# A change to a kernel

A Trainium2 kernel in raw Bass. Each change is traced through the code before it is run; then its result is given, and at the end why.

## The inputs

From the reference program:

~~~python
D_MODEL = 1024
BATCH = 1
SEQ = 1024
DEPTH = 2
DEC_BATCH = 8
DEC_SEQ = 8
PAST_LEN = 1024
PAGE_SIZE = 128
N_A = (DEPTH + 1) // 2
N_C = DEPTH // 2
HD = 64
H_A = (D_MODEL // 2) // HD
KVH = 2
HPG = H_A // KVH
L_CMP = 32
L_SEL = 64
N_SEL = 8
WINDOW = 512
ROPE_THETA = 10000.0
Q_BLOCK = 128
FORCE_BONUS = 1.0e4
NEG_INF = -1.0e30
TINY = 1.0e-30
C_B = D_MODEL // 2
CONV_W = 31
D_C = D_MODEL
POOL_WINDOWS = (2, 4, 8, 16)
N_POOL_GROUPS = 4
G_C = D_C // N_POOL_GROUPS
POOL_HIST = max(POOL_WINDOWS) - 1
D_FF = int(math.ceil(8 * D_MODEL / 3 / 256)) * 256
ALPHA = (2 * DEPTH) ** 0.25
BETA = (8 * DEPTH) ** -0.25
Q_COLS = H_A * HD
KV_COLS = KVH * HD
GATE_COLS = 3 * H_A
IN_A = Q_COLS + 6 * KV_COLS + GATE_COLS + 2 * C_B
OUT_A = Q_COLS + C_B
kernel_name = 'nsa_conformer_pool_deepnorm_step'
~~~

The reference program's inputs, by name, type and shape:

~~~text
x_prompt: float32 [1, 1024, 1024]
x_sample: float32 [8, 8, 1024]
cache_kv: float32 [1, 80, 128, 4, 2, 64]
state_win: float32 [1, 8, 512, 2, 2, 64]
state_conv: float32 [1, 8, 30, 512]
state_pool: float32 [1, 8, 15, 1024]
page_table: int32 [8, 8]
w_in_a: float32 [1, 1024, 2328]
w_cmp_k: float32 [1, 32, 64, 64]
pe_cmp_k: float32 [1, 32, 64]
w_cmp_v: float32 [1, 32, 64, 64]
pe_cmp_v: float32 [1, 32, 64]
conv_w: float32 [1, 31, 512]
conv_b: float32 [1, 512]
conv_ln_g: float32 [1, 512]
conv_ln_b: float32 [1, 512]
w_out_a: float32 [1, 1024, 1024]
w_in_c: float32 [1, 1024, 1024]
w_grp_c: float32 [1, 4, 256, 256]
scale_c: float32 [1, 1024]
w_out_c: float32 [1, 1024, 1024]
ln1_g: float32 [2, 1024]
ln1_b: float32 [2, 1024]
ln2_g: float32 [2, 1024]
ln2_b: float32 [2, 1024]
w1: float32 [2, 1024, 2816]
w3: float32 [2, 1024, 2816]
w2: float32 [2, 2816, 1024]
~~~

## The kernel

This version passes the check below. Parts that the changes do not touch are left out, as marked.

~~~python
from contextlib import ExitStack
import concourse.bass as bass
from concourse import mybir
F32 = mybir.dt.float32
F32R = mybir.dt.float32r
I32 = mybir.dt.int32
ACT = mybir.ActivationFunctionType
ALU = mybir.AluOpType
AX = mybir.AxisListType
P = 128
D = 1024
KT = D // P
NP_TOK = 1024
SB, SS = 8, 8
T = NP_TOK + SB * SS
CH = 364
NCH = 3
TP = CH * NCH
LAST = NP_TOK - 2 * CH
# ... lines 20 to 27 left out
FG = FT // 2
NB = 32
PAGES = 8
JOB = 32
# ... lines 32 to 35 left out
EPS = 1e-5
SCALE = HD ** -0.5
ALPHA = 4 ** 0.25
TAKEN = -3.0e38
W_HIST = 512
PH = 15
PUP = PH + NP_TOK
PUS = PH + SS
PUW = PUP + SB * PUS
# ... lines 45 to 47 left out
N_IN = len(IN_ORDER)
N_FFN = 3 * FT
AT_IN, AT_OUT = 0, N_IN
AT_F0 = AT_OUT + KT
AT_INC = AT_F0 + N_FFN
AT_GRP = AT_INC + KT
AT_OUTC = AT_GRP + 2
# ... lines 55 to 63 left out
PR_SC = PR_CN + 4
PR_LN = PR_SC + 8
PR_N = PR_LN + 64
# ... lines 67 to 77 left out
def build(nc, xT, wst, params, consts, att_c, smp_c, cosT, sinT, pe_t, cw_k, cw_v, hist_c, hist_p, invc,
# ... lines 79 to 81 left out
    def place(name, shape, dt, at):
        return nc.alloc_sbuf_tensor_at(name, shape, dt, offset=at)
    def size(*dims):
        n = 4
        for d in dims:
            n *= d
        return -(-n // 32) * 32
    def region(n):
        at = base[0]
        base[0] += n
        return at
    r_x = region(2 * size(KT, TP))
    r_y = region(size(KT, TP))
# ... lines 95 to 101 stand in the diff
    Y = place("Y", [P, KT, TP], F32, r_y)
    XRAW = place("XRAW", [P, KT, TP], F32, r_y)
    RAW = place("RAW", [P, RING, 1024], F32, r_w)
    WH = place("WH", [P, RING, 1024], F32R, r_w + size(RING, 1024))
    WL = place("WL", [P, RING, 1024], F32R, r_w + 2 * size(RING, 1024))
    CST = place("CST", [P, 3, P], F32, r_c)
    PR = place("PR", [P, PR_N], F32, r_c + size(3 * P))
    ident, ones_d, ones_c = CST[:, 0, :], CST[:, 1, :], CST[:, 2, :]
# ... lines 110 to 165 left out
    ST = scratch("ST", [P, 288])
# ... lines 167 to 169 left out
    def ffn_t(name, shape, dt=F32):
        t = place(name, shape, dt, f[0])
        f[0] += size(*shape[1:])
        return t
# ... lines 174 to 190 stand in the diff
    with ctx:
        PS = ctx.enter_context(nc.psum_tensor("PS", [P, 8, 512], F32))
        def sem(name):
            return ctx.enter_context(nc.semaphore(name))
# ... lines 195 to 197 left out
        w_free = sem("w_free")
# ... lines 199 to 202 left out
        full = {s: sem(f"full_{s}") for s in ("in", "out", "f0", "inc", "grp", "outc", "f1")}
        free = {s: sem(f"free_{s}") for s in ("in", "out", "inc", "grp", "outc")}
        set_free = {s: [sem(f"set_free_{s}_{q}") for q in range(2)] for s in ("f0", "f1")}
# ... lines 206 to 213 left out
        dv = sem("dv")
# ... lines 215 to 234 left out
        s_pv, s_mixed, s_outT, s_ms = sem("s_pv"), sem("s_mixed"), sem("s_outT"), sem("s_ms")
        ms_hi = sem("ms_hi")
        ln_in, ln_mean, ln_cent, ln_sq = sem("ln_in"), sem("ln_mean"), sem("ln_cent"), sem("ln_sq")
# ... lines 238 to 243 stand in the diff
        q_hi, q_lo = sem("q_hi"), sem("q_lo")
        cv_hi, cv_lo = sem("cv_hi"), sem("cv_lo")
        p_t0, p_t1, p_c0, p_c1 = sem("p_t0"), sem("p_t1"), sem("p_c0"), sem("p_c1")
        p_pv, p_mixed = sem("p_pv"), sem("p_mixed")
        p_ot, p_ohi, p_olo = sem("p_ot"), sem("p_ohi"), sem("p_olo")
        silu_done = [sem("silu_done0"), sem("silu_done1")]
        ht_done = [sem("ht_done0"), sem("ht_done1")]
        hh_done = [sem("hh_done0"), sem("hh_done1")]
        hl_done = [sem("hl_done0"), sem("hl_done1")]
        y_full = [sem("y_full0"), sem("y_full1")]
        y_free = [sem("y_free0"), sem("y_free1")]
        x_again = sem("x_again")
        up_zero, up_in, d_done, dh_done, dl_done, zh_done, zl_done = (
            sem("up_zero"), sem("up_in"), sem("d_done"), sem("dh_done"), sem("dl_done"), sem("zh_done"), sem("zl_done"))
        hp_loaded = sem("hp_loaded")
        inv_loaded = sem("inv_loaded")
        stored = sem("stored")
# ... lines 261 to 281 left out
        GU = 1 + 2 * R
        SPLITS = [(QT[:, r, :], QH[:, r, :], QL[:, r, :]) for r in range(R)] + \
# ... lines 284 to 302 left out
        def page_loads(eng, job, part):
            n, b = JOB // 2, job % 2
            for i0 in range(0, n, BATCH):
                at = JOB * b + n * part + i0
# ... lines 307 to 322 left out
        def _(sp):
# ... lines 324 to 357 left out
            for bb in range(2):
                for g in range(G):
                    for r in range(R):
                        at = 32 * (2 * bb + g) + r * SS
# ... lines 362 to 366 left out
            def sample_pages(gi):
                b2 = gi % 2
                for i0 in range(0, 2 * PAGES, BATCH):
                    at = 2 * PAGES * gi + i0
# ... lines 371 to 401 left out
        def _(pe):
            pe.sem_inc(w_free, RING)
            used = [0]
            def passes(out, w, x, start, stop):
                mm = pe.matmul(out, w[0], x[0], start=start, stop=False)
                if used[0]:
                    mm.then_inc(w_free, used[0])
# ... lines 409 to 413 left out
            def tile(n, s, bank_set, st, col=0, ks=range(KT), release=True, x_wait=False):
                pe.wait_ge(w_split, n + (1 + RING))
                for c in range(NCH):
                    for q, k in enumerate(ks):
                        if x_wait and c == 0:
                            pe.wait_ge(x_split, k + 1)
                        mm = passes(PS[:, 3 * bank_set + c, 0:CH], weight(s, col + q * P),
                                    (XH[:, k, c * CH:(c + 1) * CH], XL[:, k, c * CH:(c + 1) * CH]),
                                    q == 0, q == len(ks) - 1)
                mm.then_inc(full[st], 1)
                if release:
                    used[0] += 1
# ... lines 426 to 443 stand in the diff
                    done = 2
                else:
                    pe.wait_ge(free[st], 1)
                    tile(n0, n0 % RING, 0, st, x_wait=(st == "in"))
                    done = 1
                loops = (count - done) // 6
                if loops > 1:
                    first_of = done
                    with pe.Fori(0, loops) as it:
                        for j in range(6):
                            one(it * 6 + (first_of + j), (n0 + first_of + j) % RING, first_of + j)
# ... lines 455 to 460 stand in the diff
                    mm = pe.matmul(PS[:, c, 0:CH], ones, src[:, k, c * CH:(c + 1) * CH], start=(k == 0), stop=(k == nk - 1))
                    if k == 0 and used[0]:
                        mm.then_inc(w_free, used[0])
                        used[0] = 0
                mm.then_inc(ln_mean, 1)
            def var(sq, ones, nk, b, c):
                pe.wait_ge(ln_sq, b + c + 1)
                for k in range(nk):
                    mm = pe.matmul(PS[:, 3 + c, 0:CH], ones, sq[:, k, :], start=(k == 0), stop=(k == nk - 1))
                mm.then_inc(ln_var, 1)
# ... lines 471 to 473 left out
                for c in range(NCH):
                    var(SQC, ones_c, CT, 0, c)
            def wide_mean(L, c):
# ... lines 477 to 490 stand in the diff
            project("in", AT_IN, N_IN)
            pe.wait_ge(c_loaded, 5 * 16)
# ... lines 493 to 496 left out
            pe.wait_ge(free["in"], 2 + N_IN)
# ... lines 498 to 532 left out
            for gi in range(4):
                b2 = gi % 2
                def pairs():
                    for bb in range(2):
                        for g in range(G):
                            j = 2 * bb + g
                            at = NP_TOK + (2 * gi + bb) * SS
# ... lines 540 to 605 left out
            def scores(n):
# ... lines 607 to 615 left out
                else:
                    q = [t[feat, r, i * P:(i + 1) * P] for t in (QH, QL)]
                    keys = [t[kind == "win"] for t in (KH, KL)]
                    for h in range(-(-nk // 4)):
                        w = min(4, nk - 4 * h) * P
                        at = (k0 + 4 * h) * P
# ... lines 622 to 685 left out
            values(len(units) - 1)
            turn_out(QT_N - 1, len(units))
# ... lines 688 to 694 stand in the diff
                    tile(n, s, bank_set, st)
                def second(n, s, it, last=False):
                    pe.wait_ge(w_split, n + (2 + RING))
                    for q in range(2):
                        pe.wait_ge(hl_done[q], it + layer * FG)
                    order = [(m, c) for c in range(NCH) for m in range(KT)] if last else \
                        [(m, c) for m in range(KT) for c in range(NCH)]
                    for e, (m, c) in enumerate(order):
                        if last and e == KT + 2:
# ... lines 704 to 710 stand in the diff
                                        (HH[:, q, c * CH:(c + 1) * CH], HL[:, q, c * CH:(c + 1) * CH]),
                                        q == 0, q == 1)
                        mm.then_inc(y_full[e % 2], 1)
                    used[0] += 2
                for q in range(2):
                    pe.wait_ge(set_free[st][q], 1)
                two_tiles(st, n0, 2 * layer + 1)
                for q in range(2, 4):
                    hidden(n0 + q, (n0 + q) % RING, q % 2, q // 2)
                with pe.Fori(1, FG) as it:
                    at = 6 * it - 2
                    for q in range(2):
                        hidden(at + (n0 + q), (n0 + 4 + q) % RING, q, it * 2)
                    second(at + (n0 + 2), (n0 + 6) % RING, it)
                    for q in range(2):
# ... lines 726 to 733 stand in the diff
                n, g = AT_GRP + e // 2, POOL_ORDER[2 * e] // 2
                pe.wait_ge(dl_done, 2 * e + 2)
                for m in range(2):
                    pe.wait_ge(free["grp"], 2 * e + m + 1)
# ... lines 738 to 746 stand in the diff
            for s in free.values():
                act.sem_inc(s, 2)
            for s in set_free.values():
                act.sem_inc(s[0], 1)
            def banks(s):
                return PS[:, 3 * s:3 * s + 3, 0:CH]
            def chunks(ap):
                return ap.rearrange("p (c t) -> p c t", c=NCH)
            for s in range(RING):
                act.dma_start(RAW[:, s, :], wst[s]).then_inc(raw_loaded[s], 16)
            for k in range(KT):
                act.wait_ge(x_loaded[k], 16)
                act.activation(XH[:, k, :], XRAW[:, k, :], ACT.Copy).then_inc(x_hi, 1)
            rots = sgs = 0
            act.wait_ge(hist_loaded, 16 * CT)
            for n, name in enumerate(IN_ORDER):
                src = banks(n % 2)
                act.wait_ge(full["in"], n + 1)
# ... lines 765 to 852 left out
            def split_high(n):
                src, hi, _ = SPLITS[n]
                act.activation(hi, src, ACT.Copy).then_inc(q_hi, 1)
            def conv_norm():
# ... lines 857 to 860 left out
                for c in range(NCH):
                    act.wait_ge(ln_cent, c + 1)
                    if c:
                        act.wait_ge(ln_var, c)
                    act.activation(SQC[:, :, :], CA[:, :, c * CH:(c + 1) * CH], ACT.Square).then_inc(ln_sq, 1)
                    split_high(R + c)
# ... lines 867 to 912 stand in the diff
            def exps(n):
                i, g, kind, r, k0, nk = units[n]
                act.wait_ge(p_masked, n + 1)
                at = 208 + 8 * (n // GU % 2) + 4 * (kind == "sel") + r
                act.activation(PB[:, n % 2, 0:nk * P], PB[:, n % 2, 0:nk * P], ACT.Exp, bias=ST[:, 224 + n % 2:225 + n % 2],
                               scale=-1.0, accum_out=ST[:, at:at + 1]).then_inc(p_exp, 1)
            def cmp_exps(n):
                act.wait_ge(p_cin, n // GU + 1)
                act.activation(ST[:, 0:P], ST[:, 0:P], ACT.Exp, scale=SCALE).then_inc(p_cexp, 1)
            def second_half(n):
                if units[n][5] > first[n]:
# ... lines 924 to 926 left out
                    act.activation(PTB[:, n % 2, first[n] * P:units[n][5] * P], PS[:, 5, 0:(units[n][5] - first[n]) * P],
                                   ACT.Copy).then_inc(p_c1, 1)
            def out_high(i):
                act.wait_ge(p_ot, i + 1)
                act.activation(XH[:, 0:4, i * P:(i + 1) * P], PS[:, 5, :].rearrange("p (r q) -> p r q", r=R), ACT.Copy).then_inc(p_ohi, 1)
# ... lines 932 to 941 left out
            for c in range(CT):
                act.activation(CA[:, c, :], CA[:, c, :], ACT.Silu).then_inc(cv_act, 1)
            act.wait_ge(cv_act, CT)
            act.wait_ge(p_pv, len(units))
# ... lines 946 to 991 stand in the diff
                act.activation(XH[:, m, 0:NP_TOK], UP[:, m, PH:PUP], ACT.Copy).then_inc(dh_done, 1)
                act.activation(XH[:, m, NP_TOK:T].rearrange("p (b s) -> p b s", b=SB),
                               UP[:, m, PUP:].rearrange("p (b u) -> p b u", b=SB)[:, :, PH:], ACT.Copy).then_inc(dh_done, 1)
# ... lines 995 to 1007 stand in the diff
            chain = [0]
            def link(ins):
                chain[0] += 1
                ins.then_inc(dv, 1)
                dve.wait_ge(dv, chain[0])
            def banks(s):
                return PS[:, 3 * s:3 * s + 3, 0:CH]
            def chunks(ap):
                return ap.rearrange("p (c t) -> p c t", c=NCH)
            for s in set_free.values():
                dve.sem_inc(s[1], 1)
            dve.memset(UE[:, :, 0:CW - 1], 0.0).then_inc(ue_zeroed, 1)
            for k in range(KT):
                dve.wait_ge(x_hi, k + 1)
                dve.tensor_tensor(XL[:, k, :], XRAW[:, k, :], XHf[:, k, :], ALU.subtract).then_inc(x_split, 1)
# ... lines 1023 to 1087 left out
            for kind in range(2):
                bias = ST[:, 250 + kind:251 + kind]
# ... lines 1090 to 1102 left out
            for gi in range(4):
# ... lines 1104 to 1146 left out
                for g in range(G):
                    for bb in range(2):
                        at = (2 * gi + bb) * SS
# ... lines 1150 to 1152 left out
            def centre(x, nk, b, c):
                dve.wait_ge(ln_mean, b + c + 1)
                mean = PS[:, c:c + 1, 0:CH].to_broadcast([P, nk, CH])
                dve.tensor_tensor(x, x, mean, ALU.subtract).then_inc(ln_cent, 1)
            def conv_norm():
                for c in range(NCH):
                    centre(CA[:, :, c * CH:(c + 1) * CH], CT, 0, c)
                for n, (src, hi, lo) in enumerate(SPLITS):
                    dve.wait_ge(q_hi, n + 1)
                    dve.tensor_tensor(lo, src, hi.bitcast(F32), ALU.subtract).then_inc(q_lo, 1)
                for c in range(NCH):
                    dve.wait_ge(ln_var, c + 1)
                    dve.tensor_scalar(RSC[:, c, :], PS[:, 3 + c, 0:CH], EPS, None, ALU.add).then_inc(ln_ve, 1)
                dve.wait_ge(ln_cent, NCH)
            def conv_scale(step):
                c, part = step // CONV_STEPS, step % CONV_STEPS
                x = CA[:, :, c * CH:(c + 1) * CH]
                if part == 0:
                    dve.wait_ge(ln_sqrt, c + 1)
                    link(dve.reciprocal(RSC[:, c, :], RSC[:, c, :]))
                elif part == 1:
                    link(dve.tensor_tensor(x, x, RSC[:, c:c + 1, :].to_broadcast([P, CT, CH]), ALU.mult))
                else:
                    for k in range(CT):
                        dve.tensor_scalar(x[:, k, :], x[:, k, :], PR[:, PR_CG + k:PR_CG + k + 1], PR[:, PR_CN + k:PR_CN + k + 1],
                                          ALU.mult, ALU.add).then_inc(dv, 1)
# ... lines 1179 to 1220 stand in the diff
            dve.wait_ge(ms_hi, 1)
            link(dve.tensor_tensor(XL[:, 0:4, NP_TOK:T], MS[:, :, :], XHf[:, 0:4, NP_TOK:T], ALU.subtract))
            link(dve.memset(XH[:, 0:4, T:TP].bitcast(F32), 0.0))
            link(dve.memset(XL[:, 0:4, T:TP].bitcast(F32), 0.0))
            def cmp_probs(n):
# ... lines 1226 to 1233 left out
                dve.tensor_tensor(sc, PS[:, b, 0:P].rearrange("p (r n) -> p r n", r=R),
                                  cma[:, None, :].to_broadcast([P, R, NB]), ALU.add).then_inc(p_masked, 1)
                dve.wait_ge(p_masked, n + 1)
                link(dve.tensor_reduce(ST[:, 128:132], sc, AX.X, ALU.max))
                dve.tensor_tensor(sc, sc, ST[:, 128:132, None].to_broadcast([P, R, NB]), ALU.subtract).then_inc(p_cin, 1)
# ... lines 1239 to 1327 left out
            for c in range(CT):
                dve.wait_ge(cv_hi, c + 1)
                dve.tensor_tensor(XL[:, 4 + c, :], CA[:, c, :], XHf[:, 4 + c, :], ALU.subtract).then_inc(cv_lo, 1)
            out_low(QT_N - 1)
            def residual(st, ln):
# ... lines 1333 to 1352 stand in the diff
                    order = [(m, c) for c in range(NCH) for m in range(KT)] if last else \
                        [(m, c) for m in range(KT) for c in range(NCH)]
# ... lines 1355 to 1362 stand in the diff
                        if first_time:
                            ins = dve.scalar_tensor_tensor(out=y, in0=y, scalar=ALPHA, in1=acc, op0=ALU.mult, op1=ALU.add)
                        else:
                            ins = dve.tensor_tensor(y, y, acc, ALU.add)
                        ins.then_inc(y_free[e % 2], 1)
                        if last and m == KT - 1:
# ... lines 1369 to 1383 stand in the diff
                    dve.wait_ge(y_free[1], it * 12 + (1 - 12 + 12 * pairs_done[0]))
                    step(it, False)
                for q in range(2):
                    dve.wait_ge(y_free[q], 1 + 12 * (FG - 1 + pairs_done[0]))
                L = 2 * (pairs_done[0] // FG) + 2
                sums(FG, False, last=True)
                pairs_done[0] += FG
            for q in range(2):
# ... lines 1392 to 1407 stand in the diff
                    lo = 2 * w - 1
                    link(dve.tensor_tensor(dst[:, lo:], src[:, lo:], src[:, lo - w:PUW - w], ALU.add))
                    src, w = dst, 2 * w
                link(dve.tensor_tensor(src[:, PH:PH + 16], src[:, PH:PH + 16], INV[:, group, :], ALU.mult))
                for lo, hi in ((PH, PUP), (PUP + PH, PUW)):
                    dve.scalar_tensor_tensor(out=UP[:, m, lo:hi], in0=src[:, lo:hi], scalar=1.0 / w, in1=UP[:, m, lo:hi],
                                             op0=ALU.mult, op1=ALU.subtract).then_inc(d_done, 1)
                dve.wait_ge(d_done, 2 * e + 2)
            for e, m in enumerate(POOL_ORDER):
                dve.wait_ge(dh_done, 2 * e + 2)
                link(dve.tensor_tensor(XL[:, m, 0:NP_TOK], UP[:, m, PH:PUP], XHf[:, m, 0:NP_TOK], ALU.subtract))
                dve.tensor_tensor(XL[:, m, NP_TOK:T].rearrange("p (b s) -> p b s", b=SB),
                                  UP[:, m, PUP:].rearrange("p (b u) -> p b u", b=SB)[:, :, PH:],
                                  XHf[:, m, NP_TOK:T].rearrange("p (b s) -> p b s", b=SB), ALU.subtract).then_inc(dl_done, 1)
            for e, m in enumerate(POOL_ORDER):
                dve.wait_ge(zh_done, e + 1)
                dve.scalar_tensor_tensor(out=chunks(XL[:, m, :]), in0=banks(e % 2), scalar=PR[:, PR_SC + m:PR_SC + m + 1],
# ... lines 1425 to 1435 stand in the diff
    c = {}
    eye = np.eye(P, dtype=f)
    c["consts"] = np.stack([eye, np.full((P, P), 1.0 / D, f), np.full((P, P), 1.0 / (CT * P), f)], 1)
# ... lines 1439 to 1460 left out
    pair, tok = q // 32, q % SS
# ... lines 1462 to 1563 left out
~~~

## The check

Each version is built for the chip and then run in the instruction-level simulator with its race detector on. The run must end, and the outputs must be finite and agree with the reference within bounds. A version can fail by a data race, a semaphore race, a deadlock, NaN or inf, wrong values, a read of memory that it has not written, or a refusal by the build. The simulator fills memory that was never written with NaN and refuses most reads of bytes that still belong to an earlier tile.

## Change 1, to the kernel above

~~~diff
--- before.py
+++ after.py
@@ -95,7 +95,7 @@
     r_w = region(3 * size(RING, 1024))
     r_c = region(size(3 * P) + size(PR_N))
     r_f = base[0]
-    end = nc.sbuf_usable_end
+    end = nc.sbuf_usable_end // 32 * 32
     XH = place("XH", [P, KT, TP], F32R, r_x)
     XL = place("XL", [P, KT, TP], F32R, r_x + size(KT, TP))
     XHf, XLf = XH[:, :, :].bitcast(F32), XL[:, :, :].bitcast(F32)
@@ -174,17 +174,21 @@
     HH = ffn_t("HH", [P, 2, TP], F32R)
     HL = ffn_t("HL", [P, 2, TP], F32R)
     HHf = HH[:, :, :].bitcast(F32)
+    A1 = ffn_t("A1", [P, TP])
+    A3 = ffn_t("A3", [P, TP])
     SL = ffn_t("SL", [P, TP])
     HT = ffn_t("HT", [P, 2, TP])
     SQ = ffn_t("SQ", [P, KT, CH])
-    RS = ffn_t("RS", [P, 2, CH])
-    assert f[0] <= end
+    assert f[0] <= end - size(NCH, CH) - size(KT)
+    RS = place("RS", [P, NCH, CH], F32, end - size(NCH, CH) - size(KT))
+    CB = place("CB", [P, KT], F32, end - size(KT))
+    SQU = place("SQU", [P, KT, CH], F32, end - size(NCH, CH) - size(KT) - size(KT, CH))
     UP = place("UP", [P, KT, PUW], F32, r_f)
     s_at = r_f + size(KT, PUW)
     SUM = place("SUM", [P, 2, PUW], F32, s_at)
-    POUT = place("POUT", [P, KT, 9, PH], F32, s_at + size(2, PUW))
-    INV = place("INV", [P, 4, 16], F32, s_at + size(2, PUW) + size(KT, 9, PH))
-    assert s_at + size(2, PUW) + size(KT, 9, PH) + 256 <= end
+    INV = place("INV", [P, 4, 16], F32, s_at + size(2, PUW))
+    POUT = place("POUT", [P, KT, 9, PH], F32, s_at + size(2, PUW) + 256)
+    assert s_at + size(2, PUW) + size(KT, 9, PH) + 256 <= end - size(NCH, CH) - size(KT)
     SQC = place("SQC", [P, CT, CH], F32, pb_at)
     RSC = place("RSC", [P, NCH, CH], F32, r_t + 3 * size(TP))
     gsc = nc.dram_tensor("gate_bounce", (SB * SS, 24), F32, kind="Internal").ap()
@@ -238,6 +242,10 @@
         ln_var, ln_ve, ln_sqrt, ln_norm, ln_hi, ln_x = (sem("ln_var"), sem("ln_ve"), sem("ln_sqrt"), sem("ln_norm"),
                                                  sem("ln_hi"), sem("ln_x"))
         cv_act = sem("cv_act")
+        res_done, wn_cent, rs_done, pad_ones = sem("res_done"), sem("wn_cent"), sem("rs_done"), sem("pad_ones")
+        pool_stored = sem("pool_stored")
+        cb_done, up_scaled = sem("cb_done"), sem("up_scaled")
+        a1_done, a3_done = [sem("a1_done0"), sem("a1_done1")], sem("a3_done")
         wn_scaled, wn_hi, wn_lo, wn_y = sem("wn_scaled"), sem("wn_hi"), sem("wn_lo"), sem("wn_y")
         p_scores, p_masked, p_exp = sem("p_scores"), sem("p_masked"), sem("p_exp")
         p_cin, p_cexp, p_cpc = sem("p_cin"), sem("p_cexp"), sem("p_cpc")
@@ -426,18 +434,24 @@
             def two_tiles(st, n0, L):
                 pe.wait_ge(w_split, n0 + 2 + RING)
                 for c in range(NCH):
-                    pe.wait_ge(wn_lo, KT * (NCH * (L - 1) + c + 1))
+                    pe.wait_ge(wn_lo, (KT * NCH + 1) * (L - 1) + KT * (c + 1) + (c == NCH - 1))
                     for q in range(2):
                         for k in range(KT):
                             mm = passes(PS[:, 3 * q + c, 0:CH], weight((n0 + q) % RING, k * P),
                                         (XH[:, k, c * CH:(c + 1) * CH], XL[:, k, c * CH:(c + 1) * CH]), k == 0, k == KT - 1)
                         if c == NCH - 1:
                             mm.then_inc(full[st], 1)
+                            if q == 0:
+                                late_var(L, c)
+                    if c < NCH - 1:
+                        late_var(L, c)
                 used[0] += 2
-            def project(st, n0, count, after_norm=None):
+            def project(st, n0, count, after_norm=None, mean_of=None):
                 def one(n, s, q):
                     pe.wait_ge(free[st], n + 1)
                     tile(n0 + n, s, q % 2, st)
+                    if mean_of:
+                        early_mean(mean_of, n - 1)
                 if after_norm:
                     pe.wait_ge(free[st], 2)
                     two_tiles(st, n0, after_norm)
@@ -455,6 +469,33 @@
                     done += 6 * loops
                 for n in range(done, count):
                     one(n, (n0 + n) % RING, n)
+                if mean_of:
+                    early_mean(mean_of, count - 1)
+                    late_mean(mean_of)
+            def early_mean(L, m):
+                pe.wait_ge(res_done, KT * (L // 2) + m + 1)
+                for c in range(2):
+                    mm = pe.matmul(PS[:, 6 + c, 0:CH], ones_d, Y[:, m, c * CH:(c + 1) * CH], start=(m == 0), stop=(m == KT - 1))
+                    if used[0] and m < KT - 1:
+                        mm.then_inc(w_free, used[0])
+                        used[0] = 0
+                    if m == KT - 1:
+                        mm.then_inc(ln_mean, 1)
+            def late_mean(L):
+                for k in range(KT):
+                    mm = pe.matmul(PS[:, 2, 0:CH], ones_d, Y[:, k, 2 * CH:3 * CH], start=(k == 0), stop=(k == KT - 1))
+                    if k == 0 and used[0]:
+                        mm.then_inc(w_free, used[0])
+                        used[0] = 0
+                mm.then_inc(ln_mean, 1)
+            def late_var(L, c):
+                pe.wait_ge(ln_sq, NCH * L + c + 1)
+                if c == 2:
+                    pe.wait_ge(ln_ve, NCH * L + 1)
+                sq = SQU if L == 2 else SQ
+                for k in range(KT):
+                    mm = pe.matmul(PS[:, 6 + c % 2, 0:CH], ones_d, sq[:, k, :], start=(k == 0), stop=(k == KT - 1))
+                mm.then_inc(ln_var, 1)
             def mean(src, ones, nk, b, c):
                 pe.wait_ge(ln_in, b + c + 1)
                 for k in range(nk):
@@ -477,14 +518,11 @@
                 mean(Y, ones_d, KT, NCH * L, c)
             def wide_var(L, c):
                 var(SQ, ones_d, KT, NCH * L, c)
-            def norm_start(L):
-                wide_mean(L, 0)
-                wide_mean(L, 1)
-                wide_var(L, 0)
             def norm_rest(L):
                 wide_mean(L, 2)
-                wide_var(L, 1)
-                wide_var(L, 2)
+                if L == 4:
+                    wide_var(L, 1)
+                    wide_var(L, 2)
             def keep_warm(count, bank):
                 for _ in range(count):
                     pe.matmul(PS[:, bank, 0:3 * P], ident, CST[:, :, :].rearrange("p a n -> p (a n)"), start=True, stop=True)
@@ -688,7 +726,7 @@
             pe.wait_ge(p_olo, QT_N)
             pe.wait_ge(p_mixed, 2 * QT_N)
             pe.wait_ge(cv_lo, CT)
-            project("out", AT_OUT, KT)
+            project("out", AT_OUT, KT, mean_of=1)
             def ffn(st, layer, n0):
                 def hidden(n, s, bank_set, use):
                     pe.wait_ge(set_free[st][bank_set], use + 1)
@@ -704,7 +742,8 @@
                             wide_mean(2 * layer + 2, 0)
                         if last and e == 2 * KT + 2:
                             wide_mean(2 * layer + 2, 1)
-                            wide_var(2 * layer + 2, 0)
+                            if layer == 1:
+                                wide_var(2 * layer + 2, 0)
                         pe.wait_ge(y_free[e % 2], it * 12 + (e // 2 - 12 + 1 + 12 * FG * layer))
                         for q in range(2):
                             mm = passes(PS[:, 6 + e % 2, 0:CH], weight((s + q) % RING, m * P),
@@ -726,8 +765,6 @@
                         hidden(at + (n0 + 4 + q), (n0 + 8 + q) % RING, q, it * 2 + 1)
                 second(n0 + N_FFN - 2, (n0 + N_FFN - 2) % RING, FG, last=True)
                 norm_rest(2 * layer + 2)
-            norm_start(1)
-            norm_rest(1)
             ffn("f0", 0, AT_F0)
             project("inc", AT_INC, KT, after_norm=2)
             for e in range(4):
@@ -738,9 +775,7 @@
                     tile(n, n % RING, m, "grp", col=(e % 2) * 512 + m * 256, ks=range(2 * g, 2 * g + 2),
                          release=(e % 2 == 1 and m == 1))
             pe.wait_ge(zl_done, 8)
-            project("outc", AT_OUTC, KT)
-            norm_start(3)
-            norm_rest(3)
+            project("outc", AT_OUTC, KT, mean_of=3)
             ffn("f1", 1, AT_F1)
         @block.scalar
         def _(act):
@@ -867,46 +902,52 @@
                 for c in range(NCH):
                     act.wait_ge(ln_ve, c + 1)
                     act.activation(RSC[:, c, :], RSC[:, c, :], ACT.Sqrt).then_inc(ln_sqrt, 1)
-            def wide_norm(L, g_at, last=False):
+            def norm_high(L, g_at, before_last=None):
+                b, gain = NCH * L, PR_LN + g_at
+                bias = gain + KT
+                sq = SQU if L == 2 else SQ
+                for c in range(NCH):
+                    hi = min((c + 1) * CH, T)
+                    if c == NCH - 1:
+                        if before_last:
+                            before_last()
+                        act.activation(XH[:, :, T:T + 1], PR[:, bias:bias + KT, None], ACT.Copy).then_inc(wn_hi, 1)
+                    for k in range(KT):
+                        if k % 4 == 0:
+                            act.wait_ge(wn_cent, 2 * (NCH * (L - 1) + c) + k // 4 + 1)
+                        act.activation(XH[:, k, c * CH:hi], Y[:, k, c * CH:hi], ACT.Identity,
+                                       scale=PR[:, gain + k:gain + k + 1]).then_inc(wn_hi, 1)
+                    if c:
+                        act.wait_ge(ln_var, b + c)
+                    act.activation(sq[:, :, :], Y[:, :, c * CH:(c + 1) * CH], ACT.Square).then_inc(ln_sq, 1)
+                for c in range(NCH):
+                    act.wait_ge(ln_ve, b + c + 1)
+                    act.activation(RS[:, c, :], RS[:, c, :], ACT.Sqrt).then_inc(ln_sqrt, 1)
+            def norm_whole(L, g_at, c):
+                bias = PR_LN + g_at + KT
+                for k in range(KT):
+                    act.wait_ge(wn_scaled, KT * (NCH * (L - 1) + c) + k + 1)
+                    y = Y[:, k, c * CH:(c + 1) * CH]
+                    act.activation(y, y, ACT.Identity, bias=PR[:, bias + k:bias + k + 1]).then_inc(wn_y, 1)
+            def last_norm(L, g_at):
                 b = NCH * L
-                bias = PR_LN + g_at + KT
                 def square(c):
-                    act.wait_ge(ln_cent, b + c + 1)
-                    act.wait_ge(ln_var, b + c)
+                    act.wait_ge(wn_cent, 2 * (NCH * (L - 1) + c) + 2)
+                    if c:
+                        act.wait_ge(ln_var, b + c)
                     act.activation(SQ[:, :, :], Y[:, :, c * CH:(c + 1) * CH], ACT.Square).then_inc(ln_sq, 1)
                 def root(c):
                     act.wait_ge(ln_ve, b + c + 1)
-                    act.activation(RS[:, c % 2, :], RS[:, c % 2, :], ACT.Sqrt).then_inc(ln_sqrt, 1)
-                def high(c):
-                    for k in range(KT):
-                        act.wait_ge(wn_scaled, KT * (b - NCH + c) + k + 1)
-                        act.activation(XH[:, k, c * CH:(c + 1) * CH], Y[:, k, c * CH:(c + 1) * CH], ACT.Identity,
-                                       bias=PR[:, bias + k:bias + k + 1]).then_inc(wn_hi, 1)
-                def whole(c):
-                    for k in range(KT):
-                        act.wait_ge(wn_scaled if last else wn_lo, KT * ((b - NCH) + c) + k + 1)
-                        y = Y[:, k, c * CH:(c + 1) * CH]
-                        act.activation(y, y, ACT.Identity, bias=PR[:, bias + k:bias + k + 1]).then_inc(wn_y, 1)
+                    act.activation(RS[:, c, :], RS[:, c, :], ACT.Sqrt).then_inc(ln_sqrt, 1)
                 square(0)
                 square(1)
                 root(0)
-                if last:
-                    square(2)
-                    whole(0)
-                    root(1)
-                    whole(1)
-                    root(2)
-                    whole(2)
-                    return
-                high(0)
                 square(2)
+                norm_whole(L, g_at, 0)
                 root(1)
-                whole(0)
-                high(1)
+                norm_whole(L, g_at, 1)
                 root(2)
-                whole(1)
-                high(2)
-                whole(2)
+                norm_whole(L, g_at, 2)
             conv_norm()
             act.wait_ge(s_ms, 4)
             act.activation(XH[:, 0:4, NP_TOK:T], MS[:, :, :], ACT.Copy).then_inc(ms_hi, 1)
@@ -946,46 +987,48 @@
             for c in range(CT):
                 act.activation(XH[:, 4 + c, :], CA[:, c, :], ACT.Copy).then_inc(cv_hi, 1)
             out_high(QT_N - 1)
-            def ffn(st):
-                def pair(it, first_pair):
-                    for q in range(2):
-                        act.wait_ge(full[st], it * 4 + (2 * q + 1))
-                        if q or not first_pair:
-                            act.wait_ge(ht_done[1 - q], it * 1 + q + ht_base[0])
-                        act.activation(chunks(SL[:, :]), banks(0), ACT.Silu).then_inc(silu_done[q], 1)
-                        act.wait_ge(silu_done[q], it + (1 + ht_base[0]))
-                        act.sem_inc(set_free[st][0], 1)
-                        act.wait_ge(ht_done[q], it + (1 + ht_base[0]))
-                        if not first_pair:
-                            act.wait_ge(y_full[1], it * 12 + 12 * ht_base[0])
-                        act.activation(HH[:, q, :], HT[:, q, :], ACT.Copy).then_inc(hh_done[q], 1)
-                pair(0, True)
+            def ffn(st, L, g_at):
+                def pair(it, q, first_pair):
+                    act.wait_ge(a1_done[q], it + (1 + ht_base[0]))
+                    if q or not first_pair:
+                        act.wait_ge(ht_done[1 - q], it * 1 + q + ht_base[0])
+                    act.activation(SL[:, :], A1[:, :], ACT.Silu, bias=A1[:, T:T + 1]).then_inc(silu_done[q], 1)
+                    act.wait_ge(ht_done[q], it + (1 + ht_base[0]))
+                    if not first_pair:
+                        act.wait_ge(y_full[1], it * 12 + 12 * ht_base[0])
+                    act.activation(HH[:, q, :], HT[:, q, :], ACT.Copy).then_inc(hh_done[q], 1)
+                pair(0, 0, True)
+                norm_whole(L, g_at, 0)
+                pair(0, 1, True)
+                norm_whole(L, g_at, 1)
+                norm_whole(L, g_at, 2)
                 with act.Fori(1, FG) as it:
-                    pair(it, False)
+                    pair(it, 0, False)
+                    pair(it, 1, False)
                 ht_base[0] += FG
             ht_base = [0]
-            wide_norm(1, 0)
-            ffn("f0")
-            wide_norm(2, 16)
-            act.wait_ge(wn_lo, KT * NCH * 2)
-            for m in range(KT):
-                act.dma_start(UP[:, m, PUP:].rearrange("p (b u) -> p b u", b=SB)[:, :, 0:PH],
-                              hist_p[:, m]).then_inc(hp_loaded, 16)
-            act.dma_start(INV[:, :, :], invc).then_inc(inv_loaded, 16)
+            norm_high(1, 0)
+            ffn("f0", 1, 0)
+            def pool_loads():
+                act.wait_ge(ln_mean, NCH * 3)
+                for m in range(KT):
+                    act.dma_start(UP[:, m, PUP:].rearrange("p (b u) -> p b u", b=SB)[:, :, 0:PH],
+                                  hist_p[:, m]).then_inc(hp_loaded, 16)
+                act.dma_start(INV[:, :, :], invc).then_inc(inv_loaded, 16)
+            norm_high(2, 16, pool_loads)
             act.wait_ge(hp_loaded, 16 * KT)
             for e, m in enumerate(POOL_ORDER):
-                src = banks(e % 2)
-                act.wait_ge(full["inc"], e + 1)
-                act.activation(UP[:, m, PH:PH + 2 * CH].rearrange("p (c t) -> p c t", c=2), src[:, 0:2, :], ACT.Copy).then_inc(up_in, 1)
-                act.activation(UP[:, m, PH + 2 * CH:PUP], src[:, 2, 0:LAST], ACT.Copy).then_inc(up_in, 1)
-                act.activation(UP[:, m, PUP:].rearrange("p (b u) -> p b u", b=SB)[:, :, PH:],
-                               src[:, 2, LAST:LAST + SB * SS].rearrange("p (b s) -> p b s", b=SB), ACT.Copy).then_inc(up_in, 1)
-                act.wait_ge(up_in, 5 * e + 3)
-                act.sem_inc(free["inc"], 1)
+                act.wait_ge(cb_done, e + 1)
+                act.wait_ge(up_scaled, 3 * e + 3)
+                u = UP[:, m, PH:PUP]
+                act.activation(u, u, ACT.Identity, bias=CB[:, m:m + 1]).then_inc(up_in, 1)
+                u = UP[:, m, PUP:].rearrange("p (b u) -> p b u", b=SB)[:, :, PH:]
+                act.activation(u, u, ACT.Identity, bias=CB[:, m:m + 1]).then_inc(up_in, 1)
+                act.wait_ge(up_in, 4 * e + 2)
                 act.activation(POUT[:, m, 0, :], UP[:, m, NP_TOK:PUP], ACT.Copy).then_inc(up_in, 1)
                 act.activation(POUT[:, m, 1:, :], UP[:, m, PUP:].rearrange("p (b u) -> p b u", b=SB)[:, :, SS:], ACT.Copy).then_inc(up_in, 1)
-            act.wait_ge(up_in, 5 * KT)
-            act.dma_start(poolT, POUT[:, :, :, :]).then_inc(stored, 16)
+            act.wait_ge(up_in, 4 * KT)
+            act.dma_start(poolT, POUT[:, :, :, :]).then_inc(pool_stored, 16)
             for e, m in enumerate(POOL_ORDER):
                 act.wait_ge(d_done, 2 * (e + 1))
                 act.wait_ge(full["inc"], KT)
@@ -995,13 +1038,16 @@
             for e, m in enumerate(POOL_ORDER):
                 act.wait_ge(full["grp"], 2 * (e // 2) + 2)
                 act.activation(chunks(XH[:, m, :]), banks(e % 2), ACT.Identity, scale=PR[:, PR_SC + m:PR_SC + m + 1]).then_inc(zh_done, 1)
-            wide_norm(3, 32)
-            ffn("f1")
-            wide_norm(4, 48, last=True)
+            for c in range(NCH):
+                norm_whole(2, 16, c)
+            act.wait_ge(pool_stored, 16)
+            norm_high(3, 32)
+            ffn("f1", 3, 32)
+            last_norm(4, 48)
             for c in range(NCH):
                 act.wait_ge(wn_y, KT * (3 * NCH + c + 1))
                 act.dma_start(yT[:, :, c * CH:(c + 1) * CH], Y[:, :, c * CH:(c + 1) * CH]).then_inc(stored, 16)
-            act.wait_ge(stored, 16 * (1 + 1 + NCH))
+            act.wait_ge(stored, 16 * (1 + NCH))
             act.wait_ge(kv_stored, 9 * 16)
         @block.vector
         def _(dve):
@@ -1179,42 +1225,66 @@
                     chain[0] += CT
                     dve.wait_ge(dv, chain[0])
                     dve.sem_inc(ln_norm, 1)
+            def centre_half(L, c, h):
+                if h == 0:
+                    dve.wait_ge(ln_mean, NCH * L + c + 1)
+                bank = 6 + c if L % 2 and c < 2 else c
+                y = Y[:, 4 * h:4 * h + 4, c * CH:(c + 1) * CH]
+                dve.tensor_tensor(y, y, PS[:, bank:bank + 1, 0:CH].to_broadcast([P, 4, CH]), ALU.subtract).then_inc(wn_cent, 1)
             def wide_centre(L, c):
-                centre(Y[:, :, c * CH:(c + 1) * CH], KT, NCH * L, c)
-            def wide_norm(L, g_at, started=False, last=False):
-                b = NCH * L
-                gain, bias = PR_LN + g_at, PR_LN + g_at + KT
-                def plus_eps(c):
-                    dve.wait_ge(ln_var, b + c + 1)
-                    dve.tensor_scalar(RS[:, c % 2, :], PS[:, 3 + c, 0:CH], EPS, None, ALU.add).then_inc(ln_ve, 1)
-                def scale(c):
-                    dve.wait_ge(ln_sqrt, b + c + 1)
-                    link(dve.reciprocal(RS[:, c % 2, :], RS[:, c % 2, :]))
-                    dve.wait_ge(ln_cent, b + c + 1)
-                    for k in range(KT):
-                        y = Y[:, k, c * CH:(c + 1) * CH]
-                        dve.scalar_tensor_tensor(out=y, in0=y, scalar=PR[:, gain + k:gain + k + 1], in1=RS[:, c % 2, :],
-                                                 op0=ALU.mult, op1=ALU.mult).then_inc(wn_scaled, 1)
-                def low(c):
-                    dve.wait_ge(wn_scaled, KT * (b - NCH + c + 1))
-                    for k in range(KT):
-                        at = slice(c * CH, (c + 1) * CH)
-                        dve.wait_ge(wn_hi, KT * (b - NCH + c) + k + 1)
-                        dve.scalar_tensor_tensor(out=XL[:, k, at], in0=Y[:, k, at], scalar=PR[:, bias + k:bias + k + 1],
-                                                 in1=XHf[:, k, at], op0=ALU.add, op1=ALU.subtract).then_inc(wn_lo, 1)
-                if not started:
-                    wide_centre(L, 0)
-                    wide_centre(L, 1)
-                plus_eps(0)
-                scale(0)
+                centre_half(L, c, 0)
+                centre_half(L, c, 1)
+            def low(L, g_at, c, k):
+                gain = PR_LN + g_at
+                bias = gain + KT
+                n_hi = (KT * NCH + 1) * (L - 1) + KT * c + (c == NCH - 1)
+                at = slice(c * CH, min((c + 1) * CH, T))
+                if c == NCH - 1 and k == 0:
+                    dve.wait_ge(wn_hi, n_hi)
+                    dve.tensor_tensor(XL[:, :, T:T + 1], PR[:, bias:bias + KT, None], XHf[:, :, T:T + 1], ALU.subtract).then_inc(wn_lo, 1)
+                if k % 4 == 0:
+                    dve.wait_ge(wn_cent, 2 * (NCH * (L - 1) + c) + k // 4 + 1)
+                dve.wait_ge(wn_hi, n_hi + k + 1)
+                dve.scalar_tensor_tensor(out=XL[:, k, at], in0=Y[:, k, at], scalar=PR[:, gain + k:gain + k + 1],
+                                         in1=XHf[:, k, at], op0=ALU.mult, op1=ALU.subtract).then_inc(wn_lo, 1)
+            def plus_eps(L, c):
+                dve.wait_ge(ln_var, NCH * L + c + 1)
+                bank = 3 + c if L == 4 else 6 + c % 2
+                dve.tensor_scalar(RS[:, c, 0:min(CH, T - c * CH)], PS[:, bank, 0:min(CH, T - c * CH)], EPS, None, ALU.add).then_inc(ln_ve, 1)
+            def over(L, c):
+                dve.wait_ge(ln_sqrt, NCH * L + c + 1)
+                r = RS[:, c, 0:min(CH, T - c * CH)]
+                link(dve.reciprocal(r, r))
+            def scale(L, g_at, c):
+                gain = PR_LN + g_at
+                for k in range(KT):
+                    y = Y[:, k, c * CH:(c + 1) * CH]
+                    dve.scalar_tensor_tensor(out=y, in0=y, scalar=PR[:, gain + k:gain + k + 1], in1=RS[:, c, :],
+                                             op0=ALU.mult, op1=ALU.mult).then_inc(wn_scaled, 1)
+            pieces = [(c, k) for c in range(NCH) for k in range(-2, KT)]
+            def piece(L, g_at, c, k):
+                if k < 0:
+                    centre_half(L, c, k + 2)
+                else:
+                    low(L, g_at, c, k)
+            def norm_low(L, g_at, done=0):
+                for c, k in pieces[done:]:
+                    piece(L, g_at, c, k)
+                dve.memset(RS[:, NCH - 1, T - (NCH - 1) * CH:CH], 1.0).then_inc(pad_ones, 1)
+                dve.wait_ge(pad_ones, L)
+                for c in range(NCH):
+                    plus_eps(L, c)
+                for c in range(NCH):
+                    over(L, c)
+            def last_norm(L, g_at):
+                plus_eps(L, 0)
+                over(L, 0)
+                scale(L, g_at, 0)
                 wide_centre(L, 2)
-                for c in range(NCH):
-                    if c + 1 < NCH:
-                        plus_eps(c + 1)
-                    if not last:
-                        low(c)
-                    if c + 1 < NCH:
-                        scale(c + 1)
+                for c in range(1, NCH):
+                    plus_eps(L, c)
+                    over(L, c)
+                    scale(L, g_at, c)
             dve.wait_ge(s_exp, 8)
             dve.sem_inc(ln_in, NCH)
             conv_norm()
@@ -1333,20 +1403,26 @@
                 for m in range(KT):
                     dve.wait_ge(full[st], m + 1)
                     y = chunks(Y[:, m, :])
-                    dve.scalar_tensor_tensor(out=y, in0=y, scalar=ALPHA, in1=banks(m % 2), op0=ALU.mult, op1=ALU.add).then_inc(dv, 1)
-                    chain[0] += 1
-                    dve.wait_ge(dv, chain[0])
+                    dve.scalar_tensor_tensor(out=y, in0=y, scalar=ALPHA, in1=banks(m % 2), op0=ALU.mult, op1=ALU.add).then_inc(res_done, 1)
+                    dve.wait_ge(res_done, KT * (ln // 2) + m + 1)
                     dve.sem_inc(free[st], 1)
                 dve.sem_inc(ln_in, NCH)
             pairs_done = [0]
-            def ffn(st):
+            def ffn(st, ln, g_at):
                 def hidden(it, q):
+                    dve.wait_ge(full[st], it * 4 + (2 * q + 1))
+                    dve.tensor_tensor(chunks(A1[:, :]), banks(0), RS[:, :, :], ALU.mult).then_inc(a1_done[q], 1)
+                    dve.wait_ge(a1_done[q], it + (1 + pairs_done[0]))
+                    dve.sem_inc(set_free[st][0], 1)
                     dve.wait_ge(full[st], it * 4 + (2 * q + 2))
+                    dve.tensor_tensor(chunks(A3[:, :]), banks(1), RS[:, :, :], ALU.mult).then_inc(a3_done, 1)
+                    dve.wait_ge(a3_done, it * 2 + (q + 1 + 2 * pairs_done[0]))
+                    dve.sem_inc(set_free[st][1], 1)
                     dve.wait_ge(silu_done[q], it + (1 + pairs_done[0]))
-                    dve.tensor_tensor(chunks(HT[:, q, :]), chunks(SL[:, :]), banks(1), ALU.mult).then_inc(ht_done[q], 1)
+                    dve.scalar_tensor_tensor(out=HT[:, q, :], in0=A3[:, :], scalar=A3[:, T:T + 1], in1=SL[:, :],
+                                             op0=ALU.add, op1=ALU.mult).then_inc(ht_done[q], 1)
                     dve.wait_ge(ht_done[q], it + (1 + pairs_done[0]))
-                    dve.sem_inc(set_free[st][1], 1)
-                def low(it, q):
+                def hidden_low(it, q):
                     dve.wait_ge(hh_done[q], it + (1 + pairs_done[0]))
                     dve.tensor_tensor(HL[:, q, :], HT[:, q, :], HHf[:, q, :], ALU.subtract).then_inc(hl_done[q], 1)
                 def sums(it, first_time, last=False):
@@ -1355,8 +1431,10 @@
                     if first_time:
                         dve.wait_ge(wn_y, KT * NCH * (2 * (pairs_done[0] // FG) + 1))
                     for e, (m, c) in enumerate(order):
-                        if last and e in (KT + 2, 2 * KT + 2):
-                            wide_centre(L, c - 1)
+                        if last and L == 4 and c and m in (3, 4):
+                            centre_half(L, c - 1, m - 3)
+                        if last and L == 2 and e >= KT + 3:
+                            piece(L, 16, *pieces[e - KT - 3])
                         y = Y[:, m, c * CH:(c + 1) * CH]
                         acc = PS[:, 6 + e % 2, 0:CH]
                         dve.wait_ge(y_full[e % 2], it * 12 + (e // 2 - 12 + 1 + 12 * pairs_done[0]))
@@ -1369,15 +1447,19 @@
                             for q in range(2):
                                 dve.wait_ge(y_free[q], 1 + 12 * (FG - 1 + pairs_done[0]) + (KT // 2) * (c + 1))
                             dve.sem_inc(ln_in, 1)
-                for q in range(2):
-                    hidden(0, q)
-                    low(0, q)
+                hidden(0, 0)
+                hidden_low(0, 0)
+                scale(ln, g_at, 0)
+                hidden(0, 1)
+                hidden_low(0, 1)
+                scale(ln, g_at, 1)
+                scale(ln, g_at, 2)
                 def step(it, first_time):
                     hidden(it, 0)
                     sums(it, first_time)
-                    low(it, 0)
+                    hidden_low(it, 0)
                     hidden(it, 1)
-                    low(it, 1)
+                    hidden_low(it, 1)
                 step(1, True)
                 with dve.Fori(2, FG) as it:
                     dve.wait_ge(y_free[0], it * 12 + (1 - 12 + 12 * pairs_done[0]))
@@ -1392,16 +1474,28 @@
                 dve.sem_inc(y_free[q], 1)
             dve.wait_ge(x_again, 16 * KT)
             residual("out", 1)
-            wide_norm(1, 0)
-            ffn("f0")
-            wide_norm(2, 16, started=True)
+            norm_low(1, 0)
+            ffn("f0", 1, 0)
+            norm_low(2, 16, (NCH - 1) * KT - 3)
             dve.memset(UP[:, :, 0:PH], 0.0).then_inc(up_zero, 1)
             dve.wait_ge(up_zero, 1)
             dve.wait_ge(hp_loaded, 16 * KT)
             dve.wait_ge(inv_loaded, 16)
             for e, m in enumerate(POOL_ORDER):
                 group = m // 2
-                dve.wait_ge(up_in, 5 * e + 5)
+                dve.wait_ge(full["inc"], e + 1)
+                acc = banks(e % 2)
+                dve.tensor_tensor(UP[:, m, PH:PH + 2 * CH].rearrange("p (c t) -> p c t", c=2), acc[:, 0:2, :],
+                                  RS[:, 0:2, :], ALU.mult).then_inc(up_scaled, 1)
+                dve.tensor_tensor(UP[:, m, PH + 2 * CH:PUP], acc[:, 2, 0:LAST], RS[:, 2, 0:LAST], ALU.mult).then_inc(up_scaled, 1)
+                dve.tensor_tensor(UP[:, m, PUP:].rearrange("p (b u) -> p b u", b=SB)[:, :, PH:],
+                                  acc[:, 2, LAST:LAST + SB * SS].rearrange("p (b s) -> p b s", b=SB),
+                                  RS[:, 2, LAST:LAST + SB * SS].rearrange("p (b s) -> p b s", b=SB), ALU.mult).then_inc(up_scaled, 1)
+                dve.tensor_copy(CB[:, m:m + 1], acc[:, 2, LAST + SB * SS:LAST + SB * SS + 1]).then_inc(cb_done, 1)
+                dve.wait_ge(up_scaled, 3 * e + 3)
+                dve.wait_ge(cb_done, e + 1)
+                dve.sem_inc(free["inc"], 1)
+                dve.wait_ge(up_in, 4 * e + 4)
                 src, w = UP[:, m, :], 1
                 for s in range(group + 1):
                     dst = SUM[:, s % 2, :]
@@ -1425,11 +1519,13 @@
                                          in1=chunks(XHf[:, m, :]), op0=ALU.mult, op1=ALU.subtract).then_inc(zl_done, 1)
                 dve.wait_ge(zl_done, e + 1)
                 dve.sem_inc(free["grp"], 1)
+            for c in range(NCH):
+                scale(2, 16, c)
             dve.wait_ge(wn_y, KT * NCH * 2)
             residual("outc", 3)
-            wide_norm(3, 32)
-            ffn("f1")
-            wide_norm(4, 48, started=True, last=True)
+            norm_low(3, 32)
+            ffn("f1", 3, 32)
+            last_norm(4, 48)
 def constants():
     import numpy as np
     f = np.float32
~~~

### Trace

1. The hunks in order.
 - `end` is rounded down to 32 bytes.
 - FFN buffers: A1 and A3 are added. RS grows to 3 chunks near `end`. CB and SQU are new. INV now precedes POUT.
 - New semaphores: `res_done`, `wn_cent`, `rs_done`, `pad_ones`, `pool_stored`, `cb_done`, `up_scaled`, `a1_done`, `a3_done`.
 - PE: `two_tiles` gains `late_var` (banks 6, 7). `project` gains `early_mean` (banks 6, 7) and `late_mean` (bank 2). `norm_start` goes. `wide_var` stays for L=4 only.
 - ACT: `norm_high`, `norm_whole` and `last_norm` replace `wide_norm`. SiLU reads A1. The pool input becomes a bias add in place.
 - DVE: centring by halves, `low` before the deviation is known, `RS` multiplied into the hidden tiles and into UP, and `scale` deferred.

2. Algebra. XH+XL holds gain times the centred Y, and column T=1088 holds the norm bias. CH=364, so T is column 360 of chunk 2. `memset(RS[:, 2, 360:364], 1.0)` precedes `plus_eps`, which writes only 0:360. ACT takes Sqrt of the whole row, and 1 stays 1. `over` inverts only 0:360. So A1[:, T] is W·bias unscaled, and SiLU(A1 + A1[:,T]) and (A3 + A3[:,T])·SL are the old values. In the pool, LAST=296 and LAST+64=360, so CB takes the same column. The values agree.

3. Are columns 1089..1091 of XH and XL unwritten? Halves 0:4 are memset over T:TP. The others are filled over TP by the copies from CA. Later `zh_done` writes `chunks(XH[:, m, :])` in full. RS's pad is set before any full-width Sqrt or multiply. No NaN source shows.

4. Counts of `wn_hi` and `wn_lo`. Each norm gives 24+1. For L=1, c=2, `n_hi` = 17, which is exactly the T-column copy; k=0 waits 18. PE waits 8, 16, 25. For L=2 it waits 33, 41, 50. For `wn_cent`, L=2 c=0 waits 7 and 8, after six increments from L=1. For `wn_scaled`, L=2 starts at 25, and L=4 c=2 ends at 96. `wn_y`: the sums wait 24 in layer 0 and 72 in layer 1; the pool path waits 48. All match.

5. `early_mean`. "out" has 8 tiles: the first outside `one`, then n=1..7 run `early_mean` for m=0..6, then m=7 follows. `res_done` waits are 1..8 for L=1 and 9..16 for L=3. `ln_mean` goes 4, 5, then 6 from `late_mean`, matching `NCH*L+c+1`. Bank 2 was read by residual m=6, covered by `res_done` 8. `centre_half` reads 6, 7, 2 for odd L, which agrees.

6. Does `late_var` collide with a reader? Bank 6 at c=0 waits `ln_sq`, and that Square waited for both centre halves, so the mean has been read. Bank 7 is alike. c=2 reuses bank 6 after `ln_ve` ≥ 3L+1, the `plus_eps` of chunk 0. For L=2 the sums also read banks 6 and 7, and `low` of chunk 0 finishes at e=20, before e=22 and 23. What holds PE is `norm_rest(2)`: its `wide_mean(2, 2)` waits `ln_in` 9, given only after `y_free` covers all twelve per bank. The FFN's `second` writes bank 6 only after `hl_done`, which follows all `plus_eps` reads.

7. Cycle for L=1? DVE runs centre 0, low 0 (needs XH of chunk 0), centre 1, low 1, centre 2, low 2, and then `plus_eps`. ACT before chunk 2 needs `ln_var` 4, given after PE's c=0 matmuls, which need `wn_lo` 8. Before Square 2 it needs `ln_var` 5, after `wn_lo` 16. PE's c=2 matmuls need `wn_lo` 25, whose XH parts precede Square 2 in ACT. `late_var(1, 2)` needs `ln_ve` 4, from a DVE free of PE by then. It closes.

8. L=2 inside the sums. Pieces run at e=11..23, thirteen of them, and `norm_low` starts at (3-1)*8-3=13. The piece at e=11 needs `ln_mean` 7, issued by PE at e=10. e=21 needs 8, issued at e=18. e=23 (c=1, k=0) waits `wn_hi` 34; ACT emits it before its `ln_var` wait. No stall.

9. L=4. Halves run at e=11, 12, 19, 20. `wide_var(4,0)` at e=18 waits `ln_sq` 13, whose Square waits `wn_cent` 20. After that, `plus_eps` 0, root 0, scale 0, centre 2, Square 2 and variance 2 follow in turn. `scale` has no direct wait on `wn_cent`, yet `over` waits `ln_sqrt`, and ACT reached that Sqrt past its own `wn_cent` waits. That supplies the same-engine read-after-write ordering that, by the Trainium skill's Vector page, program order and the DRAIN do not give.

10. FFN hand-offs. DVE writes A1, waits `a1_done`, and frees bank set 0. Next use: ACT's SiLU was waited through `silu_done` before HT. `a3_done` reaches 2·it+q+1 per layer, and both slices are waited before the read. SL is rewritten after `ht_done[1-q]`. ACT `pair(0,0)`, `norm_whole(0)`, `pair(0,1)` face DVE `hidden 0`, `scale 0`, `hidden 1`: same order. `set_free[st][0]` now has ACT's initial increment and later DVE ones. PE's wait ≥1 is met by the first alone, since DVE adds only after `full[st]`, which follows that wait.

11. Pool overlays. UP takes 8·1223·4=39136 bytes, SUM 9792, INV 256, POUT 4320. SQ lies where SUM and INV go, so the early INV load would hit it; L=2 uses SQU instead. SQU starts at `end`-16064. INV ends at r_f+49184. With three ring slots r_f is about 144 KB above `base` and `end` about 208 KiB above it, leaving some 3 KB between. RING, `base` and PR_N are left out, so this is an estimate. POUT may overlap SQU, but it is written after `cb_done`, which DVE gives past all `ln_var` waits. `pool_loads` waits `ln_mean` 9, when PE has finished HH and HL and DVE its sums.

12. Pool counts. `up_in` is 4 per e: ACT waits 4e+2, DVE 4e+4, and the DMA waits 32. `up_scaled` is 3e+3. `wait_ge(pool_stored, 16)` guards POUT before SQ is reused at L=3. `stored` ends at 1+3 DMAs.

13. Do RS, CB, A1 and A3 overwrite live attention buffers in L=1? The placements are left out. Their writes follow `res_done` and the out projection, which waits on the whole attention. In the printed lines the kv stores are awaited only at the end, and their sources are not printed.

14. Weighing: no printed line fails. The riskiest access is the `late_var` write to bank 6 for L=2, closed by the `ln_in` wait in `norm_rest`. Next is INV beside SQU, which rests on an estimated sum. A pass is forecast.

Verdict before the run: it passes the check (chance of passing: 75 in 100).

### Result

The version passed the check. It also gave the right result on a Trainium2 chip.

## Why change 1 passed

A near version failed with a data race:

~~~text
RaceCondition: Single-core race (core 0)
WRITE(SQ_110) without proper synchronization with prior op READ(POUT_117) that updates stored to 32, but this WRITE only waited on stored >= 16. The prior op is SDMA packets on HWDGE queue of Activation (qActDynamicHW) engines 0,1,2,3,4,5,6,7,8,9,10,11,12,13,14,15 (#83 on engine 0).
Prior Instruction I-12772 : ACT DMACopy wait:S[up_in]>=32 out=[dt.float32@poolT_set:[[1080, 128], [1, 1080]]] in=[dt.float32@POUT_117_set:[[1080, 128], [1, 1080]]] queue=qActDynamicHW mode=Copy oob_is_err=True cce_op=AluOpType.bypass single_packet=False ant_dge_precooked=True  update:S[stored]+=16
[cut]
~~~

From that version to this one:

~~~diff
--- before.py
+++ after.py
@@ -244,4 +244,5 @@
         cv_act = sem("cv_act")
         res_done, wn_cent, rs_done, pad_ones = sem("res_done"), sem("wn_cent"), sem("rs_done"), sem("pad_ones")
+        pool_stored = sem("pool_stored")
         cb_done, up_scaled = sem("cb_done"), sem("up_scaled")
         a1_done, a3_done = [sem("a1_done0"), sem("a1_done1")], sem("a3_done")
@@ -1028,5 +1029,5 @@
                 act.activation(POUT[:, m, 1:, :], UP[:, m, PUP:].rearrange("p (b u) -> p b u", b=SB)[:, :, SS:], ACT.Copy).then_inc(up_in, 1)
             act.wait_ge(up_in, 4 * KT)
-            act.dma_start(poolT, POUT[:, :, :, :]).then_inc(stored, 16)
+            act.dma_start(poolT, POUT[:, :, :, :]).then_inc(pool_stored, 16)
             for e, m in enumerate(POOL_ORDER):
                 act.wait_ge(d_done, 2 * (e + 1))
@@ -1040,4 +1041,5 @@
             for c in range(NCH):
                 norm_whole(2, 16, c)
+            act.wait_ge(pool_stored, 16)
             norm_high(3, 32)
             ffn("f1", 3, 32)
@@ -1046,5 +1048,5 @@
                 act.wait_ge(wn_y, KT * (3 * NCH + c + 1))
                 act.dma_start(yT[:, :, c * CH:(c + 1) * CH], Y[:, :, c * CH:(c + 1) * CH]).then_inc(stored, 16)
-            act.wait_ge(stored, 16 * (1 + 1 + NCH))
+            act.wait_ge(stored, 16 * (1 + NCH))
             act.wait_ge(kv_stored, 9 * 16)
         @block.vector
~~~

The riskiest place is POUT. The added A1 and A3 push SQ up by 8768 bytes. If the FFN buffers start at r_f (that line is left out), SQ spans r_f+39360 to r_f+51008 and POUT now spans r_f+49184 to r_f+53504, so 1824 bytes are shared. By the same sum the old SQ ended at r_f+42240, below the old POUT at r_f+48928. That spacing kept the old kernel safe without a wait.

L=2 squares into `SQU`. The next write of SQ is the Square in `norm_high(3, 32)`. ACT issues both the poolT DMA and that Square, but issue order does not make a DMA finish; the Trainium skill's DMA page names the full completion count as the only ordering. `act.wait_ge(pool_stored, 16)` supplies it: one DMA adds to this semaphore, so 16 means POUT has been read.

The near version lacked that wait, and its pool store incremented `stored`. The message names exactly this pair: WRITE(SQ_110) against READ(POUT_117), the DMA taking `stored` to 32 while the write had waited for only 16. The other increment is in left-out lines. The last wait drops to `16 * (1 + NCH)` = 64, because the pool store no longer counts there.

The trace in hindsight. The forecast was right. Step 12 decided it: `wait_ge(pool_stored, 16)` "guards POUT before SQ is reused at L=3", which is the near version's race. Step 11 placed SQ over SUM and INV without saying that it also reaches POUT; step 12 supplies that. The final step ranked bank 6 and INV beside SQU above this pair, though the near run shows POUT against SQ to be the one that broke. Steps 11 and 13 rested on left-out lines: the ring size, `base`, PR_N and the attention placements. The simulator pass settles for the simulated run that INV against SQU and the attention buffers do not race; the chip run shows only a right result.

To carry over. When new buffers shift an overlaid region, recompute which DMA sources it now covers, and check that the first later write is ordered behind a wait for that DMA's full count, on a semaphore that no other DMA in flight with it can raise, or at a count that takes in all the DMAs in flight with it that raise it.
